# PSUM bank assignment for the input transposes at the start of a two-layer fp32r trunk kernel

A Trainium2 kernel in Tile, reviewed for correctness before it was run.

## The reference

~~~python
import jax, jax.numpy as jnp
from jax import lax
import numpy as np
D_MODEL = 1024
BATCH = 1
SEQ = 512
DEPTH = 2
D_FF = 2816
N_HEADS = 16
N_KV_GROUPS = 2
HEADS_PER_GROUP = N_HEADS // N_KV_GROUPS
HEAD_DIM = 64
CMP_LEN = 32
CMP_STRIDE = 16
CMP_HIDDEN = 256
SEL_LEN = 64
N_SELECT = 16
WINDOW = 512
Q_BLOCK = 128
POOL_WINDOWS = (2, 4, 8, 16)
POOL_GROUP_DIM = 128
POOL_WIDTH = len(POOL_WINDOWS) * POOL_GROUP_DIM
N_BRANCHES = 2
Q_WIDTH = N_HEADS * HEAD_DIM
KV_WIDTH = N_KV_GROUPS * HEAD_DIM
N_NSA_GATES = 3 * N_HEADS
IN_SPLITS = (Q_WIDTH, KV_WIDTH, KV_WIDTH, KV_WIDTH, KV_WIDTH, KV_WIDTH, KV_WIDTH,
             N_NSA_GATES, POOL_WIDTH, N_BRANCHES * D_MODEL)
IN_WIDTH = sum(IN_SPLITS)
RMS_EPS = 1e-6
ALIBI_MAX_BIAS = 8.0
kernel_name = "hybrid_pool_nsa_macaron_gated"
def rmsnorm(x, g):
    xf = x.astype(jnp.float32)
    y = xf * lax.rsqrt(jnp.mean(xf * xf, axis=-1, keepdims=True) + RMS_EPS)
    return (y * g.astype(jnp.float32)).astype(x.dtype)
def swiglu(x, w_gate, w_up, w_down):
    return (jax.nn.silu(x @ w_gate) * (x @ w_up)) @ w_down
def masked_softmax(s, mask):
    s = jnp.where(mask, s.astype(jnp.float32), -1e30)
    s = s - jnp.max(s, axis=-1, keepdims=True)
    p = jnp.where(mask, jnp.exp(s), 0.0)
    return p / jnp.maximum(jnp.sum(p, axis=-1, keepdims=True), 1e-30)
def alibi_slopes():
    h = jnp.arange(1, N_HEADS + 1, dtype=jnp.float32)
    m = jnp.exp2(-ALIBI_MAX_BIAS * h / N_HEADS)
    return m.reshape(N_KV_GROUPS, HEADS_PER_GROUP)
def multiscale_pool(u, w_group, scale):
    B, T, _ = u.shape
    n_g = len(POOL_WINDOWS)
    uf = u.astype(jnp.float32)
    cs = jnp.cumsum(uf, axis=1)
    pos = jnp.arange(T, dtype=jnp.float32)
    outs = []
    for gi, w in enumerate(POOL_WINDOWS):
        c = cs[..., gi * POOL_GROUP_DIM:(gi + 1) * POOL_GROUP_DIM]
        lag = jnp.pad(c, ((0, 0), (w, 0), (0, 0)))[:, :T]
        cnt = jnp.minimum(pos + 1.0, float(w))[None, :, None]
        outs.append((c - lag) / cnt)
    pooled = jnp.stack(outs, axis=2)
    delta = (pooled - uf.reshape(B, T, n_g, POOL_GROUP_DIM)).astype(u.dtype)
    mixed = jnp.einsum('btgc,gcd->btgd', delta, w_group).reshape(B, T, POOL_WIDTH)
    return mixed * scale
def compress_tokens(kv, pos_emb, w1, w2):
    B, T = kv.shape[:2]
    n_cmp = (T - CMP_LEN) // CMP_STRIDE + 1
    idx = jnp.arange(n_cmp)[:, None] * CMP_STRIDE + jnp.arange(CMP_LEN)[None, :]
    blocks = kv[:, idx] + pos_emb[None, None, :, None, :]
    blocks = blocks.transpose(0, 1, 3, 2, 4).reshape(B, n_cmp, N_KV_GROUPS, CMP_LEN * HEAD_DIM)
    return jax.nn.gelu(blocks @ w1) @ w2
def cmp_to_sel_overlap(T):
    n_cmp = (T - CMP_LEN) // CMP_STRIDE + 1
    n_sel = T // SEL_LEN
    cs = np.arange(n_cmp)[:, None] * CMP_STRIDE
    ss = np.arange(n_sel)[None, :] * SEL_LEN
    ov = np.clip(np.minimum(cs + CMP_LEN, ss + SEL_LEN) - np.maximum(cs, ss), 0, None) / CMP_LEN
    return jnp.asarray(ov, dtype=jnp.float32)
def nsa_attention(q, k_cmp, v_cmp, k_slc, v_slc, k_win, v_win, gates):
    B, T = q.shape[:2]
    n_cmp = k_cmp.shape[1]
    n_sel = T // SEL_LEN
    n_top = min(N_SELECT, n_sel)
    slopes = alibi_slopes()[None, :, :, None, None]
    overlap = cmp_to_sel_overlap(T)
    cmp_end = jnp.arange(n_cmp) * CMP_STRIDE + CMP_LEN - 1
    kb = k_slc.reshape(B, n_sel, SEL_LEN, N_KV_GROUPS, HEAD_DIM).transpose(0, 3, 1, 2, 4)
    vb = v_slc.reshape(B, n_sel, SEL_LEN, N_KV_GROUPS, HEAD_DIM).transpose(0, 3, 1, 2, 4)
    kw_pad = jnp.pad(k_win, ((0, 0), (WINDOW, 0), (0, 0), (0, 0)))
    vw_pad = jnp.pad(v_win, ((0, 0), (WINDOW, 0), (0, 0), (0, 0)))
    gather = jax.vmap(jax.vmap(lambda blk, ix: blk[ix]))
    sel_ids = jnp.arange(n_sel)
    n_sel_keys = n_top * SEL_LEN
    def query_block(c):
        q0 = c * Q_BLOCK
        t = q0 + jnp.arange(Q_BLOCK)
        qc = lax.dynamic_slice_in_dim(q, q0, Q_BLOCK, axis=1)
        gc = lax.dynamic_slice_in_dim(gates, q0, Q_BLOCK, axis=1)
        dist_c = (t[:, None] - cmp_end[None, :]).astype(jnp.float32)
        s = jnp.einsum('bqghd,bngd->bghqn', qc, k_cmp) - slopes * dist_c
        p_cmp = masked_softmax(s, dist_c >= 0)
        o_cmp = jnp.einsum('bghqn,bngd->bqghd', p_cmp.astype(v_cmp.dtype), v_cmp)
        score = jnp.einsum('bghqn,nj->bgqj', p_cmp, overlap)
        cur = t // SEL_LEN
        valid = sel_ids[None, :] * SEL_LEN <= t[:, None]
        forced = valid & ((sel_ids[None, :] == 0) | (sel_ids[None, :] == cur[:, None])
                          | (sel_ids[None, :] == cur[:, None] - 1))
        score = jnp.where(forced, jnp.inf, jnp.where(valid, score, -jnp.inf))
        _, idx = lax.top_k(score, n_top)
        ks = gather(kb, idx).reshape(B, N_KV_GROUPS, Q_BLOCK, n_sel_keys, HEAD_DIM)
        vs = gather(vb, idx).reshape(B, N_KV_GROUPS, Q_BLOCK, n_sel_keys, HEAD_DIM)
        kpos = (idx[..., None] * SEL_LEN + jnp.arange(SEL_LEN)).reshape(B, N_KV_GROUPS, Q_BLOCK, n_sel_keys)
        dist_s = (t[None, None, :, None] - kpos)[:, :, None]
        s = jnp.einsum('bqghd,bgqkd->bghqk', qc, ks) - slopes * dist_s.astype(jnp.float32)
        p = masked_softmax(s, dist_s >= 0)
        o_slc = jnp.einsum('bghqk,bgqkd->bqghd', p.astype(vs.dtype), vs)
        kw = lax.dynamic_slice_in_dim(kw_pad, q0, WINDOW + Q_BLOCK, axis=1)
        vw = lax.dynamic_slice_in_dim(vw_pad, q0, WINDOW + Q_BLOCK, axis=1)
        wpos = q0 - WINDOW + jnp.arange(WINDOW + Q_BLOCK)
        dist_w = t[:, None] - wpos[None, :]
        mask_w = (dist_w >= 0) & (dist_w < WINDOW) & (wpos[None, :] >= 0)
        s = jnp.einsum('bqghd,bkgd->bghqk', qc, kw) - slopes * dist_w.astype(jnp.float32)
        p = masked_softmax(s, mask_w)
        o_win = jnp.einsum('bghqk,bkgd->bqghd', p.astype(vw.dtype), vw)
        return gc[..., 0:1] * o_cmp + gc[..., 1:2] * o_slc + gc[..., 2:3] * o_win
    out = lax.map(query_block, jnp.arange(T // Q_BLOCK))
    return out.transpose(1, 0, 2, 3, 4, 5).reshape(B, T, N_HEADS * HEAD_DIM)
def setup_inputs(seed: int = 0) -> dict:
    key = jax.random.key(seed)
    ks = jax.random.split(key, 24)
    def dense(k, shape, fan_in):
        return jax.random.normal(k, shape, jnp.float32) * (fan_in ** -0.5)
    def gain(k, shape):
        return 1.0 + 0.01 * jax.random.normal(k, shape, jnp.float32)
    L = DEPTH
    return {
        "x": jax.random.normal(ks[0], (BATCH, SEQ, D_MODEL), jnp.float32),
        "ffn1_norm": gain(ks[1], (L, D_MODEL)),
        "ffn1_w_gate": dense(ks[2], (L, D_MODEL, D_FF), D_MODEL),
        "ffn1_w_up": dense(ks[3], (L, D_MODEL, D_FF), D_MODEL),
        "ffn1_w_down": dense(ks[4], (L, D_FF, D_MODEL), D_FF),
        "mix_norm": gain(ks[5], (L, D_MODEL)),
        "w_in": dense(ks[6], (L, D_MODEL, IN_WIDTH), D_MODEL),
        "cmp_pos": 0.1 * jax.random.normal(ks[7], (L, CMP_LEN, HEAD_DIM), jnp.float32),
        "cmp_k_w1": dense(ks[8], (L, CMP_LEN * HEAD_DIM, CMP_HIDDEN), CMP_LEN * HEAD_DIM),
        "cmp_k_w2": dense(ks[9], (L, CMP_HIDDEN, HEAD_DIM), CMP_HIDDEN),
        "cmp_v_w1": dense(ks[10], (L, CMP_LEN * HEAD_DIM, CMP_HIDDEN), CMP_LEN * HEAD_DIM),
        "cmp_v_w2": dense(ks[11], (L, CMP_HIDDEN, HEAD_DIM), CMP_HIDDEN),
        "pool_w": dense(ks[12], (L, len(POOL_WINDOWS), POOL_GROUP_DIM, POOL_GROUP_DIM), POOL_GROUP_DIM),
        "pool_scale": 1.0 + 0.1 * jax.random.normal(ks[13], (L, POOL_WIDTH), jnp.float32),
        "w_branch_pool": dense(ks[14], (L, POOL_WIDTH, D_MODEL), POOL_WIDTH),
        "w_branch_nsa": dense(ks[15], (L, Q_WIDTH, D_MODEL), Q_WIDTH),
        "w_out": dense(ks[16], (L, D_MODEL, D_MODEL), D_MODEL),
        "ffn2_norm": gain(ks[17], (L, D_MODEL)),
        "ffn2_w_gate": dense(ks[18], (L, D_MODEL, D_FF), D_MODEL),
        "ffn2_w_up": dense(ks[19], (L, D_MODEL, D_FF), D_MODEL),
        "ffn2_w_down": dense(ks[20], (L, D_FF, D_MODEL), D_FF),
        "final_norm": gain(ks[21], (D_MODEL,)),
    }
def reference(x, ffn1_norm, ffn1_w_gate, ffn1_w_up, ffn1_w_down, mix_norm, w_in, cmp_pos,
              cmp_k_w1, cmp_k_w2, cmp_v_w1, cmp_v_w2, pool_w, pool_scale, w_branch_pool,
              w_branch_nsa, w_out, ffn2_norm, ffn2_w_gate, ffn2_w_up, ffn2_w_down, final_norm):
    B, T, _ = x.shape
    split_points = list(np.cumsum(IN_SPLITS)[:-1])
    q_scale = HEAD_DIM ** -0.5
    for l in range(DEPTH):
        x = x + 0.5 * swiglu(rmsnorm(x, ffn1_norm[l]), ffn1_w_gate[l], ffn1_w_up[l], ffn1_w_down[l])
        h = rmsnorm(x, mix_norm[l])
        proj = h @ w_in[l]
        (q, kc, vc, ksl, vsl, kwn, vwn, g_nsa, u_pool, g_merge) = jnp.split(proj, split_points, axis=-1)
        kv_shape = (B, T, N_KV_GROUPS, HEAD_DIM)
        q = (q * q_scale).reshape(B, T, N_KV_GROUPS, HEADS_PER_GROUP, HEAD_DIM)
        k_cmp = compress_tokens(kc.reshape(kv_shape), cmp_pos[l], cmp_k_w1[l], cmp_k_w2[l])
        v_cmp = compress_tokens(vc.reshape(kv_shape), cmp_pos[l], cmp_v_w1[l], cmp_v_w2[l])
        nsa_gates = jax.nn.sigmoid(g_nsa).reshape(B, T, N_KV_GROUPS, HEADS_PER_GROUP, 3)
        o_nsa = nsa_attention(q, k_cmp, v_cmp, ksl.reshape(kv_shape), vsl.reshape(kv_shape),
                              kwn.reshape(kv_shape), vwn.reshape(kv_shape), nsa_gates)
        o_pool = multiscale_pool(u_pool, pool_w[l], pool_scale[l])
        g_pool, g_attn = jnp.split(jax.nn.sigmoid(g_merge), 2, axis=-1)
        merged = g_pool * (o_pool @ w_branch_pool[l]) + g_attn * (o_nsa @ w_branch_nsa[l])
        x = x + merged @ w_out[l]
        x = x + 0.5 * swiglu(rmsnorm(x, ffn2_norm[l]), ffn2_w_gate[l], ffn2_w_up[l], ffn2_w_down[l])
    return rmsnorm(x, final_norm)
_drawn_inputs = setup_inputs
def setup_inputs(seed=0):
    import zlib
    import numpy as np
    out = dict(_drawn_inputs(seed))
    spreads = {}
    factors = {'ffn1_norm': 8.0,
     'mix_norm': 7.584,
     'cmp_pos': 2.876,
     'ffn2_norm': 8.0,
     'final_norm': 5.479}
    for name, (base, spread) in spreads.items():
        noise = np.random.default_rng([zlib.crc32(name.encode()), seed]).standard_normal(out[name].shape)
        drawn = base * np.exp(spread * noise) if base else spread * noise
        out[name] = __import__('jax').numpy.asarray(drawn.astype(out[name].dtype))
    for name, factor in factors.items():
        out[name] = (out[name] * factor).astype(out[name].dtype)
    return out
~~~

## The kernel before

This version deadlocked:

~~~text
DeadlockException: Deadlock detected!
Tile Kc_12346 (needed by I-12347, InstMemset from kernel.py::400) is waiting for a slot of tag 'Kc' (without tag= or offset=, a tile's tag is its name) of pool 'sb' (bufs=2); all of that tag's slots are held by Kc_3228, Kc_3234.
Tile ps_pt_153 (needed by I-154, InstMatmult from kernel.py::704) is waiting for a slot of tag 'pt' of pool 'ps' (bufs=2); all of that tag's slots are held by ps_pt_117, ps_pt_144.
Tile wr_455 (needed by I-456, InstDMACopy from kernel.py::71) is waiting for a slot of tag 'wr' (without tag= or offset=, a tile's tag is its name) of pool 'sb' (bufs=3); all of that tag's slots are held by wr_197, wr_387, wr_91.
If the tiles on a line above must be live at the same time, raise bufs= for their tag or give some of them another tag.
  line 775, in kernel: with tile.TileContext(nc) as tc:
~~~

~~~python
from contextlib import ExitStack
import numpy as np
import concourse.bacc as _bacc
import concourse.bass as bass
import concourse.tile as tile
from concourse import mybir
from concourse.bass_utils import run_bass_kernel_spmd
from concourse.masks import make_identity
F32 = mybir.dt.float32
F32R = mybir.dt.float32r
AF = mybir.ActivationFunctionType
ALU = mybir.AluOpType
AX = mybir.AxisListType
P = 128
T = 512
TB = T // P
D = 1024
ND = D // P
DEPTH = 2
NFF = 2816 // P
H = 16
G = 2
DH = 64
NCMP = 31
EPS = 1e-6
MASKED = 1e30
OFF_KC, OFF_KS, OFF_KW, OFF_GATE = 1024, 1280, 1536, 1792
OFF_POOL, OFF_GP, OFF_GA = 1840, 2352, 3376
SLOPES = [float(np.float32(2.0 ** (-(h + 1) / 2))) for h in range(H)]
BANKS = {"mm": 2, "sc": 3, "pt": 2, "pv": 1}
FF_CHUNKS = ((0, 8), (8, 8), (16, 6))
ROWS = {"ffn1_norm": 0, "mix_norm": 16, "ffn2_norm": 32, "final_norm": 48,
        "pool_scale": 56, "cmp_pos": 64}
N_ROWS = 96
def f32(ap):
    return ap.bitcast(F32)
def bc(ap, axis, n):
    return ap.unsqueeze(axis).broadcast_to(
        list(ap.shape[:axis]) + [n] + list(ap.shape[axis:])
    )
class Trunk:
    def __init__(self, ctx, tc, io):
        self.tc, self.nc, self.io = tc, tc.nc, io
        self.dx = {}
        self.sb = ctx.enter_context(tc.tile_pool(name="sb", bufs=1))
        self.ps = ctx.enter_context(
            tc.tile_pool(name="ps", bufs=2, space=bass.MemoryType.PSUM)
        )
        self.dr = ctx.enter_context(
            tc.tile_pool(name="dr", bufs=1, space=bass.MemoryType.DRAM)
        )
    def unit(self, tag, bufs, dt=F32, name=None, shape=(P, T)):
        return self.sb.tile(list(shape), dt, tag=tag, bufs=bufs, name=name or tag)
    def whole(self, shape, name, bufs=1):
        n = int(np.prod(shape[1:]))
        t = self.unit(name, bufs, F32, name, (P, -(-n // 64) * 64))[:, :n]
        return t if len(shape) == 2 else t.rearrange("p (a b) -> p a b", a=shape[1])
    def s(self, name="s"):
        return self.unit("s", 5, F32, name)
    def pr(self, name="pr"):
        return self.unit("pr", 5, F32R, name)
    def big(self, dt, name):
        return self.unit("A", 3, dt, name, (P, 8, T))
    def sm(self, w, name="sm"):
        return self.unit("sm", 12, F32, name, (P, w))
    def bank(self, tag):
        return self.ps.tile([P, T], F32, tag=tag, bufs=BANKS[tag], name="ps_" + tag)
    def load(self, src, kt, cols):
        raw = self.unit("wr", 3, F32, "wr", (P, 2048))
        v = raw[:, : kt * cols].rearrange("p (k c) -> p k c", k=kt)
        self.nc.sync.dma_start(v, src.rearrange("(k p) c -> p k c", p=P))
        return v
    def wsplit(self, v):
        a, b = v.shape[1], v.shape[2]
        out = []
        for nm in ("wh", "wl"):
            t = self.unit("w", 6, F32R, nm, (P, 1024))
            out.append(t[:, : a * b].rearrange("p (a b) -> p a b", a=a))
        hi, lo = out
        self.split(hi, lo, v)
        return hi, lo
    def split(self, hi, lo, src):
        self.nc.scalar.activation(hi, src, AF.Copy)
        self.nc.vector.tensor_sub(lo, src, f32(hi))
    def mm3(self, out, terms, first=True, last=True):
        n = len(terms)
        for i, (lh, ll, rh, rl) in enumerate(terms):
            self.nc.tensor.matmul(out, lh, rh, start=first and i == 0, stop=False)
            self.nc.tensor.matmul(out, lh, rl, start=False, stop=False)
            self.nc.tensor.matmul(out, ll, rh, start=False,
                                  stop=last and i == n - 1)
    def proj(self, tag, w, act):
        out = self.bank(tag)
        hi, lo = w
        self.mm3(
            out,
            [(hi[:, k], lo[:, k], act[k][0], act[k][1]) for k in range(hi.shape[1])],
        )
        return out
    def constants(self):
        nc, io = self.nc, self.io
        const = self.whole
        self.ident = const((P, P), "ident")
        make_identity(nc, self.ident)
        self.ones = const((P, P), "ones")
        nc.vector.memset(self.ones, 1.0)
        small = const((P, 64), "small")
        self.mhalf, self.qcol, self.block = (small[:, a:b] for a, b in ((0, 4), (4, 12), (12, 14)))
        nc.vector.memset(self.mhalf, -0.5)
        self.cols = const((P, N_ROWS), "cols")
    def load_columns(self, names):
        nc, io = self.nc, self.io
        rows = self.s("rows")[:, :P]
        r0 = min(ROWS[nm] for nm in names)
        n = 0
        for nm in names:
            src = io[nm]
            if nm == "cmp_pos":
                src = src.rearrange("l (a b) c -> (l a) (b c)", b=2)
            elif nm == "final_norm":
                src = src.rearrange("(k c) -> k c", c=P)
            else:
                src = src.rearrange("l (k c) -> (l k) c", c=P)
            r = ROWS[nm] - r0
            n = max(n, r + src.shape[0])
            nc.scalar.dma_start(rows[r : r + src.shape[0]], src)
        pt = self.bank("pv")
        nc.tensor.transpose(pt[:, :n], rows[:n], self.ident[:n, :n])
        nc.vector.tensor_copy(self.cols[:, r0 : r0 + n], pt[:, :n])
    def constants2(self):
        nc = self.nc
        const = self.whole
        self.dist = const((P, T), "dist")
        nc.gpsimd.iota(self.dist, pattern=[[-1, T]], base=384, channel_multiplier=1,
                       allow_small_or_imprecise_dtypes=True)
        nc.gpsimd.affine_select(out=self.dist, in_=self.dist, pattern=[[-1, T]],
                                compare_op=ALU.is_ge, fill=MASKED, base=384,
                                channel_multiplier=1)
        self.distc = const((P, T), "distc")
        for j in range(4):
            sl = self.distc[32 * j : 32 * j + 32]
            nc.gpsimd.iota(sl, pattern=[[1, T]], base=-31, channel_multiplier=-16,
                           allow_small_or_imprecise_dtypes=True)
            nc.gpsimd.affine_select(out=sl, in_=sl, pattern=[[1, T]],
                                    compare_op=ALU.is_ge, fill=MASKED, base=-31,
                                    channel_multiplier=-16)
        for h in range(H):
            e = h % 2
            nc.gpsimd.memset(self.qcol[e * DH : e * DH + DH, h // 2 : h // 2 + 1],
                             -(DH ** -0.5) / SLOPES[h])
        nc.gpsimd.memset(self.block, 0.0)
        for j in range(4):
            nc.gpsimd.memset(self.block[32 * j : 32 * j + 32, j % 2 : j % 2 + 1], 1.0)
        self.ramp = const((P, 4, 16), "ramp")
        for g in range(4):
            for t in range(2 << g):
                nc.gpsimd.memset(self.ramp[:, g, t : t + 1],
                                 float(np.float32((2 << g) / (t + 1))))
    def gain(self, x, col):
        g = self.cols[:, col : col + 1]
        hi = self.unit("xg", 16, F32R, "xh")
        lo = self.unit("xg", 16, F32R, "xl")
        self.gained = (
            self.nc.scalar.activation(hi, x, AF.Copy, scale=g),
            self.nc.vector.scalar_tensor_tensor(lo, x, g, f32(hi), ALU.mult, ALU.subtract),
        )
        return hi, lo
    def norm_piece(self, d, x, row, split=True):
        nc = self.nc
        if d == 0:
            self.xnext = []
        if split:
            self.xnext.append(self.gain(x, row + d))
        if d == 0:
            self.acc = self.s("acc")
            nc.scalar.activation(self.acc, x, AF.Square)
        else:
            sq = self.s("sq")
            nc.scalar.activation(sq, x, AF.Square)
            nc.vector.tensor_add(self.acc, self.acc, sq)
        if d == ND - 1:
            self.xg, self.inv = self.xnext, None
    def stats(self):
        nc = self.nc
        st = self.bank("pv")
        for tb in range(TB):
            nc.tensor.matmul(st[:, 2 * tb : 2 * tb + 2], self.acc[:, tb * P : tb * P + P],
                             self.ones[:, :2], start=True, stop=True)
        self.inv_rms(st[:, : 2 * TB : 2])
        R = self.inv_rms_rows() if self.xg else None
        self.inv = (self.inv[0], R)
    @property
    def R(self):
        if self.inv is None:
            self.stats()
        return self.inv[1]
    @property
    def rcol(self):
        if self.inv is None:
            self.stats()
        return self.inv[0]
    def inv_rms(self, sums):
        v = self.sm(TB, "v")
        self.nc.vector.tensor_scalar(v, sums, 1.0 / D, EPS, ALU.mult, ALU.add)
        rcol = self.whole((P, TB), "rcol", 2)
        self.nc.gpsimd.tensor_tensor(rcol, v, self.mhalf, op=ALU.pow)
        self.inv = (rcol, None)
    def inv_rms_rows(self):
        nc = self.nc
        dg = self.s("dg").rearrange("p (b c) -> p b c", b=TB)
        nc.vector.tensor_mul(dg, bc(self.ident, 1, TB), bc(self.rcol, 2, P))
        rp = self.bank("pv")
        nc.tensor.matmul(rp, self.ones, dg.rearrange("p b c -> p (b c)"), start=True, stop=True)
        R = self.unit("R", 1, F32, "R")
        nc.vector.tensor_copy(R, rp)
        return R
    def run_steps(self, steps, nxt=0):
        fetches = [i for i, (f, _) in enumerate(steps) if f]
        for i, (_, run) in enumerate(steps):
            while nxt < len(fetches) and (nxt == 0 or fetches[nxt - 1] <= i):
                steps[fetches[nxt]][0]()
                nxt += 1
            run()
    def units(self, src, n, kt, cols, cut, use, rows=False, pre=None):
        steps = []
        per = (kt if rows else cols) // cut
        for b in range(n):
            box = {}
            for u in range(per):
                def fetch(b=b, u=u, box=box):
                    if u == 0:
                        box["raw"] = self.load(src(b), kt, cols)
                    raw, sl = box["raw"], slice(u * cut, u * cut + cut)
                    box[u] = self.wsplit(raw[:, sl] if rows else raw[:, :, sl])
                    if pre:
                        pre(b * per + u)
                def run(b=b, u=u, box=box):
                    use(b * per + u, box.pop(u))
                steps.append((fetch, run))
        return steps
    def ffn(self, wg, wu, wd, on_x):
        nc = self.nc
        steps = []
        for ci, (f0, nf) in enumerate(FF_CHUNKS):
            last = ci == len(FF_CHUNKS) - 1
            st = {"act": []}
            def cols(w, f0=f0):
                return lambda b: w[:, f0 * P + b * 256 : f0 * P + b * 256 + 256]
            def gate(i, w, st=st):
                g = self.proj("sc", w, self.xg)
                z = st[i] = self.s("z")
                nc.vector.tensor_mul(z, g, self.R)
                nc.scalar.activation(z, z, AF.Silu)
            def up(i, w, st=st):
                up = self.proj("pt", w, self.xg)
                if i % 4 == 0:
                    st["t"] = self.big(F32R, "act")
                z, u = st.pop(i), self.s("u")
                nc.vector.tensor_mul(u, up, self.R)
                nc.vector.tensor_mul(u, u, z)
                hi, lo = st["t"][:, i % 4], st["t"][:, 4 + i % 4]
                self.split(hi, lo, u)
                st["act"].append((hi, lo))
            def down(d, w, st=st, last=last):
                o = self.proj("mm", w, st["act"])
                x = self.x[d]
                nc.vector.scalar_tensor_tensor(x, o, 0.5, x, ALU.mult, ALU.add)
                if last:
                    on_x(d, x)
            g = self.units(cols(wg), nf // 2, 8, 256, P, gate)
            u = self.units(cols(wu), nf // 2, 8, 256, P, up)
            for i in range(0, nf, 2):
                steps += g[i : i + 2] + u[i : i + 2]
            steps += self.units(
                lambda b, f0=f0, nf=nf: wd[f0 * P : (f0 + nf) * P, b * 256 : b * 256 + 256],
                4, nf, 256, P, down)
        return steps
    def key_cmp_in(self, j, w):
        p = self.proj("mm", w, self.xg)
        xt = self.unit("pc", 2, F32, "Xc").rearrange("p (g t) -> p g t", g=G)
        for g in range(G):
            for par in range(2):
                rows = slice(g * DH, g * DH + DH)
                self.nc.vector.tensor_mul(xt[par * DH : par * DH + DH, g],
                                          p[rows, par::2], self.R[rows, par::2])
        self.Xc[j] = xt
    def keys(self, br, w):
        nc = self.nc
        p = self.proj("mm", w, self.xg)
        kk = self.s("kk")
        nc.vector.tensor_mul(kk, p, self.R)
        for g in range(G):
            same = slice(g * DH, g * DH + DH)
            other = slice(DH - g * DH, 2 * DH - g * DH)
            src, hi, lo = kk[same], self.KH[g], self.KL[g]
            nc.scalar.activation(hi[same, br], src, AF.Copy)
            nc.vector.tensor_sub(lo[same, br], src, f32(hi[same, br]))
            nc.scalar.activation(hi[other, br], src, AF.Copy)
            nc.vector.tensor_sub(lo[other, br], src, f32(hi[same, br]))
    def values(self, tb):
        nc = self.nc
        p = self.bank("mm")
        blk = slice(tb * P, tb * P + P)
        self.mm3(p[:, :304], [(xh[:, blk], xl[:, blk], self.wvh[:, k, :304],
                               self.wvl[:, k, :304]) for k, (xh, xl) in enumerate(self.xg)])
        pv = p[:, :256].rearrange("p (a c) -> p a c", a=4)
        r = self.rcol[:, tb : tb + 1]
        nc.scalar.activation(self.V[:, tb, :, 0], pv, AF.Copy, scale=r)
        nc.vector.scalar_tensor_tensor(self.V[:, tb, :, 1], pv, r,
                                       f32(self.V[:, tb, :, 0]), ALU.mult, ALU.subtract)
        nc.scalar.activation(self.gates[:, tb], p[:, 256:304], AF.Sigmoid, scale=r)
    def key_value_steps(self, l):
        nc = self.nc
        w_in = self.io["w_in"][l]
        self.Xc = [None, None]
        box = {}
        def fetch_kv(br):
            off = (OFF_KS, OFF_KW)[br]
            if br == 0:
                self.wvh, self.wvl = self.big(F32R, "wvh"), self.big(F32R, "wvl")
            raw = self.load(w_in[:, off : off + 256], 8, 256)
            box[br] = self.wsplit(raw[:, :, :P])
            c = slice(br * P, br * P + P)
            self.split(self.wvh[:, :, c], self.wvl[:, :, c], raw[:, :, P:])
            if br == 1:
                gr = self.s("gr")[:, : 8 * 48].rearrange("p (k c) -> p k c", k=8)
                nc.sync.dma_start(
                    gr, w_in[:, OFF_GATE : OFF_GATE + 48].rearrange("(k p) c -> p k c", p=P))
                self.split(self.wvh[:, :, 256:304], self.wvl[:, :, 256:304], gr)
        def run_kv(br):
            if br == 0:
                self.KH = [self.unit("K", 4, F32R, "KH", (P, 2, T)) for _ in range(G)]
                self.KL = [self.unit("K", 4, F32R, "KL", (P, 2, T)) for _ in range(G)]
            self.keys(br, box.pop(br))
        def run_v(tb):
            if tb == 0:
                self.V = self.unit("V", 1, F32R, "V", (P, TB, 4, 2, DH))
                self.gates = self.unit("gates", 1, F32, "gates", (P, TB, 48))
            self.values(tb)
        steps = self.units(lambda b: w_in[:, OFF_KC : OFF_KC + 256], 1, 8, 256, P, self.key_cmp_in)
        steps += [(lambda br=br: fetch_kv(br), lambda br=br: run_kv(br)) for br in range(2)]
        steps += [(None, lambda tb=tb: run_v(tb)) for tb in range(TB)]
        return steps
    def compress_steps(self, l, which):
        nc, io = self.nc, self.io
        w1 = io[("cmp_k_w1", "cmp_v_w1")[which]][l]
        w2 = io[("cmp_k_w2", "cmp_v_w2")[which]][l]
        pos = self.cols[:, ROWS["cmp_pos"] + 16 * l : ROWS["cmp_pos"] + 16 * l + 16]
        st = {}
        def blocks(i):
            X = self.Xc[which]
            bl = self.s("bl")[:, :256].rearrange("p (k m) -> p k m", k=4)
            nc.vector.memset(bl[:, :, 62:], 0.0)
            b4 = bl[:, :, :62].rearrange("p k (g n) -> p k g n", g=G)
            for g in range(G):
                src = bass.AP(tensor=X.tensor, offset=X[:, g, 4 * i : 4 * i + 1].offset,
                              ap=[list(X.ap[0]), [1, 4], [8, NCMP]])
                nc.vector.tensor_add(b4[:, :, g], src, bc(pos[:, 4 * i : 4 * i + 4], 2, NCMP))
            hl = self.pr("blk").rearrange("p (k r m) -> p k r m", k=4, r=2)
            self.split(hl[:, :, 0], hl[:, :, 1], bl)
            st[i] = hl.rearrange("p k r m -> p k (r m)")
        def use(i, w):
            if i == 0:
                st["hid"] = self.bank("sc")
            bl = st.pop(i)
            for k in range(4):
                for part in range(2):
                    nc.tensor.matmul(st["hid"][:, :256], bl[:, k], w[part][:, k],
                                     start=i + k + part == 0, stop=i == 3 and k == 3 and part == 1)
        steps = self.units(lambda b: w1[b * 1024 : b * 1024 + 1024], 2, 8, 256, 4, use, rows=True,
                           pre=blocks)
        steps.append((None, lambda: self.compress_out(w2, st["hid"], which)))
        return steps
    def compress_out(self, w2, hid, which):
        nc = self.nc
        hs = self.s("hs")[:62, :256]
        nc.scalar.activation(hs, hid[64:126, :256], AF.Copy)
        nc.vector.tensor_add(hs, hid[:62, :256], hs)
        nc.scalar.activation(hs, hs, AF.Gelu_apprx_tanh)
        tp = self.bank("pt")
        for c in range(2):
            nc.tensor.transpose(tp[:, c * 62 : c * 62 + 62], hs[:, c * P : c * P + P],
                                self.ident[:62, :62])
        w2r = self.s("w2r")[:, :128].rearrange("p (c d) -> p c d", c=2)
        nc.sync.dma_start(w2r, w2.rearrange("(c p) d -> p c d", p=P))
        w2h, w2l = self.pr("w2h"), self.pr("w2l")
        if which == 0:
            hh, hl = self.pr("hh")[:, :124], self.pr("hl")[:, :124]
            self.split(hh, hl, tp[:, :124])
            w2h, w2l = (w[:, :256].rearrange("p (c r d) -> p c r d", c=2, r=2)
                        for w in (w2h, w2l))
            self.split(w2h, w2l, bc(w2r, 2, 2))
            kp = self.bank("pv")
            self.mm3(kp[:, :62], [
                (w2h[:, c].rearrange("p r d -> p (r d)"), w2l[:, c].rearrange("p r d -> p (r d)"),
                 hh[:, c * 62 : c * 62 + 62], hl[:, c * 62 : c * 62 + 62]) for c in range(2)])
            self.Kc = []
            for g in range(G):
                kc = self.unit("Kc", 2, F32R, "Kc", (P, 2, 192))
                nc.gpsimd.memset(f32(kc), 0.0)
                for e in range(2):
                    rows, c = slice(e * DH, e * DH + DH), 64 + 32 * e
                    self.split(kc[rows, 0, c : c + NCMP], kc[rows, 1, c : c + NCMP],
                               kp[rows, g * NCMP : g * NCMP + NCMP])
                self.Kc.append(kc)
            return
        hh, hl = (self.pr(n).rearrange("p (a j n) -> p a j n", a=4, j=4) for n in ("hh", "hl"))
        nc.gpsimd.memset(f32(hh), 0.0)
        nc.gpsimd.memset(f32(hl), 0.0)
        src = bc(tp[:, :124].rearrange("p (a n) -> p a n", a=4), 2, 4)
        for a in range(4):
            self.split(hh[:, a, :, :NCMP], hl[:, a, :, :NCMP], src[:, a])
        w2h, w2l = (w[:, :128].rearrange("p (c d) -> p c d", c=2) for w in (w2h, w2l))
        self.split(w2h, w2l, w2r)
        self.Vc = []
        for g in range(G):
            vp = self.bank("pv")
            self.mm3(vp[:, :DH], [
                (hh[:, 2 * c + g].rearrange("p j n -> p (j n)"),
                 hl[:, 2 * c + g].rearrange("p j n -> p (j n)"), w2h[:, c], w2l[:, c])
                for c in range(2)])
            vm = self.s("vm")[:, :128].rearrange("p (j d) -> p j d", j=2)
            nc.vector.tensor_mul(vm, bc(vp[:, :DH], 1, 2), bc(self.block, 2, DH))
            vc = self.unit("Vc", 2, F32R, "Vc", (P, 2, 2, DH))
            self.split(vc[:, :, 0], vc[:, :, 1], vm)
            self.Vc.append(vc)
    def pool_weights(self, l):
        nc = self.nc
        pw = self.s("pw").rearrange("p (g c) -> p g c", g=4)
        nc.sync.dma_start(pw, self.io["pool_w"][l].rearrange("g c d -> c g d"))
        self.pwh, self.pwl = (self.wvh[:, i : i + 4, 384:] for i in (0, 4))
        self.split(self.pwh, self.pwl, pw)
        self.mixed = self.big(F32R, "mixed")
    def pool_unit(self, l, g, w):
        nc = self.nc
        if g == 0:
            self.pool_weights(l)
        p = self.proj("mm", w, self.xg)
        u = self.s("u")
        nc.vector.tensor_mul(u, p, self.R)
        a = u
        for st in range(g + 1):
            sh = 1 << st
            b = self.s("win")
            nc.vector.tensor_copy(b[:, :sh], a[:, :sh])
            nc.vector.tensor_add(b[:, sh:], a[:, sh:], a[:, : T - sh])
            a = b
        n = 2 << g
        nc.vector.tensor_mul(a[:, :n], a[:, :n], self.ramp[:, g, :n])
        nc.vector.scalar_tensor_tensor(a, a, 1.0 / n, u, ALU.mult, ALU.subtract)
        dh, dl = self.pr("dh"), self.pr("dl")
        self.split(dh, dl, a)
        self.delta[g] = (dh, dl)
    def pool_mix(self, l, g):
        nc = self.nc
        dh, dl = self.delta.pop(g)
        p = self.bank("mm")
        self.mm3(p, [(self.pwh[:, g], self.pwl[:, g], dh, dl)])
        sc = self.cols[:, ROWS["pool_scale"] + 4 * l + g : ROWS["pool_scale"] + 4 * l + g + 1]
        hi, lo = self.mixed[:, g], self.mixed[:, 4 + g]
        nc.scalar.activation(hi, p, AF.Copy, scale=sc)
        nc.vector.scalar_tensor_tensor(lo, p, sc, f32(hi), ALU.mult, ALU.subtract)
    def query_unit(self, m, w):
        nc = self.nc
        p = self.proj("mm", w, self.xg)
        qn = self.s("qn")
        nc.vector.scalar_tensor_tensor(qn, p, self.qcol[:, m : m + 1], self.R, ALU.mult, ALU.mult)
        qh, ql = (self.unit("x", 8, F32R, n) for n in ("qh", "ql"))
        self.split(qh, ql, qn)
        self.qs[m] = qh, ql
    def cmp_probs(self, qd):
        nc = self.nc
        kc = self.Kc[qd // 2]
        sp = self.bank("sc")
        self.mm3(sp, [(kc[:, 0, 64 - 64 * e : 192 - 64 * e], kc[:, 1, 64 - 64 * e : 192 - 64 * e],
                       *self.qs[2 * qd + e]) for e in range(2)])
        st = self.s("st")
        nc.vector.tensor_add(st, sp, self.distc)
        tp = self.bank("pt")
        for qb in range(TB):
            nc.tensor.transpose(tp[:, qb * P : qb * P + P], st[:, qb * P : qb * P + P], self.ident)
        t3 = tp.rearrange("p (a n) -> p a n", n=32)
        m = self.sm(16, "mc")
        nc.vector.tensor_reduce(m, t3, axis=AX.X, op=ALU.min)
        nc.vector.tensor_scalar(m, m, 1e20, None, ALU.min)
        e = self.s("ec")
        e3 = e.rearrange("p (a n) -> p a n", n=32)
        nc.vector.tensor_sub(e3, t3, bc(m, 2, 32))
        for j in range(4):
            ej = e3[:, j::4]
            nc.scalar.activation(ej, ej, AF.Exp, scale=-SLOPES[4 * qd + j])
        c = self.sm(16, "cc")
        nc.vector.tensor_reduce(c, e3, axis=AX.X, op=ALU.add)
        nc.vector.tensor_scalar(c, c, 1e-30, None, ALU.max)
        nc.vector.reciprocal(c, c)
        c3 = c.rearrange("p (b j) -> p b j", j=4)
        nc.vector.tensor_mul(c3, c3, self.gates[:, :, 12 * qd : 12 * qd + 12 : 3])
        nc.gpsimd.tensor_mul(e3, e3, bc(c, 2, 32))
        tp = self.bank("pt")
        for qb in range(TB):
            nc.tensor.transpose(tp[:, qb * P : qb * P + P], e[:, qb * P : qb * P + P], self.ident)
        self.pc[qd] = []
        for e in range(2):
            pc = self.unit("pc", 2, F32R, "pc")
            me, other = slice(e * DH, e * DH + DH), slice(DH - e * DH, 2 * DH - e * DH)
            nc.scalar.activation(pc[me], tp[me], AF.Copy)
            nc.vector.tensor_sub(pc[other], tp[me], f32(pc[me]))
            self.pc[qd].append(pc)
    def pair_probs(self, m):
        nc = self.nc
        g, (qh, ql) = m // 4, self.qs.pop(m)
        KH, KL = self.KH[g], self.KL[g]
        heads = []
        for j in range(2):
            h = 2 * m + j
            probs = self.probs[h] = {}
            heads.append((h, probs, self.sm(8, "m"), self.sm(8, "c")))
            for br in range(2):
                i = 4 * (m % 2) + 2 * j + br
                chunk = self.tbuf[i // 3][:, i % 3 * 1280 : i % 3 * 1280 + 1280]
                w = 0
                for qb in range(TB):
                    probs[qb, br] = chunk[:, w : w + P * (qb + 1)]
                    w += P * (qb + 1)
        def scores(qb, brs):
            nk = P * (qb + 1)
            sps = [self.bank("sc")[:, : len(brs) * nk].rearrange("p (r k) -> p r k", r=len(brs))
                   for _ in range(2)]
            for i, (q, K) in enumerate(((qh, KH), (qh, KL), (ql, KH))):
                for j, sp in enumerate(sps):
                    rows = slice(j * DH, j * DH + DH)
                    nc.tensor.matmul(sp, q[rows, qb * P : qb * P + P],
                                     K[rows, brs[0] : brs[-1] + 1, :nk], start=i == 0, stop=i == 2)
            for r, br in enumerate(brs):
                i = 2 * qb + br
                for (h, probs, mi, c), sp in zip(heads, sps):
                    t = probs[qb, br]
                    nc.vector.tensor_tensor_reduce(t, sp[:, r], self.dist[:, T - nk :], SLOPES[h],
                                                   3e38, ALU.add, ALU.min, mi[:, i : i + 1])
                    nc.scalar.activation(t, t, AF.Exp, scale=-1.0, bias=mi[:, i : i + 1],
                                         accum_out=c[:, i : i + 1])
        for qb in range(TB):
            for brs in ((0, 1),) if qb < 2 else ((0,), (1,)):
                scores(qb, brs)
        for h, probs, _, c in heads:
            nc.vector.reciprocal(c, c)
            c3 = c.rearrange("p (b r) -> p b r", r=2)
            nc.vector.tensor_mul(c3, c3, self.gates[:, :, 3 * h + 1 : 3 * h + 3])
            for (qb, br), t in probs.items():
                i = 2 * qb + br
                nc.vector.tensor_scalar(t, t, c[:, i : i + 1], None, ALU.mult)
    def head_out(self, h):
        nc = self.nc
        g, probs = h // 8, self.probs.pop(h)
        ops = []
        for br in range(2):
            for kbs in ((0,), (1,), (2, 3)):
                tp = self.bank("pt")
                w, place = 0, []
                for kb in kbs:
                    place.append((kb, w))
                    for qb in range(kb, TB):
                        nc.tensor.transpose(tp[:, w : w + P],
                                            probs[qb, br][:, kb * P : kb * P + P], self.ident)
                        w += P
                ph, pl = self.pr("ph"), self.pr("pl")
                self.split(ph[:, :w], pl[:, :w], tp[:, :w])
                for kb, w0 in place:
                    n = T - kb * P
                    for pp in (ph, pl):
                        ops.append((self.V[:, kb, 2 * br + g].rearrange("p a d -> p (a d)"),
                                    pp[:, w0 : w0 + n], n))
        ops.append((self.Vc[g][:, h % 2].rearrange("p a d -> p (a d)"),
                    self.pc[h // 4][h % 4 // 2], T))
        out = self.bank("pv")
        for i, (lhsT, rhs, n) in enumerate(ops):
            nc.tensor.matmul(out[:, T - n :], lhsT, rhs, start=i == 0, stop=i == len(ops) - 1)
        tmp = self.s("otmp")
        nc.scalar.activation(tmp[:DH], out[DH:], AF.Copy)
        r = (h % 2) * DH
        if r == 0:
            self.o = self.s("o")
        nc.vector.tensor_add(self.o[r : r + DH], out[:DH], tmp[:DH])
        if r and h < H - 1:
            nc.sync.dma_start(self.dO[h // 2], self.o)
    def mixer(self, l, on_x):
        nc, io = self.nc, self.io
        w_in = io["w_in"][l]
        def scratch(name):
            return self.dr.tile([ND, P, T], F32, tag=f"{name}{l}", name=f"{name}{l}")
        dx, dP, dB, dA, self.dO = (scratch(n) for n in ("dx", "dP", "dB", "dA", "dO"))
        self.dx[l] = dx
        self.qs, self.pc, self.probs, self.delta = {}, {}, {}, {}
        def win(off):
            return lambda b: w_in[:, off + b * 256 : off + b * 256 + 256]
        def gate_to(dst):
            def use(d, w):
                p = self.proj("mm", w, self.xg)
                z = self.s("z")
                nc.vector.tensor_mul(z, p, self.R)
                nc.sync.dma_start(dst[d], z)
            return use
        def branch_pool(i, w):
            mixed = [(self.mixed[:, g], self.mixed[:, 4 + g]) for g in range(4)]
            for j in range(2):
                c = slice(j * P, j * P + P)
                p = self.proj("mm", (w[0][:, :, c], w[1][:, :, c]), mixed)
                z = self.s("bp")
                nc.scalar.activation(z, p, AF.Copy)
                nc.sync.dma_start(dB[2 * i + j], z)
        def pairs(off, use):
            return self.units(win(off), 4, 8, 256, P, use)
        q = pairs(0, self.query_unit)
        gp, ga = pairs(OFF_GP, gate_to(dP)), pairs(OFF_GA, gate_to(dA))
        u = self.units(win(OFF_POOL), 2, 8, 256, P, lambda g, w: self.pool_unit(l, g, w))
        bp = self.units(lambda b: io["w_branch_pool"][l][:, b * T : b * T + T], 2, 4, T, 256,
                        branch_pool)
        steps = self.key_value_steps(l)
        ck, cv = self.compress_steps(l, 0), self.compress_steps(l, 1)
        mix = [(None, lambda g=g: self.pool_mix(l, g)) for g in range(4)]
        steps += [ck[0], u[0], ck[1], u[1], ck[2], mix[0], u[2], ck[3], mix[1], u[3], cv[0],
                  mix[2], q[0], cv[1], ck[4], mix[3], q[1], cv[2], bp[0], cv[3], bp[1], cv[4],
                  bp[2]]
        def start():
            self.tbuf = [self.big(F32, "tbuf").rearrange("p k t -> p (k t)") for _ in range(3)]
        steps += [bp[3], (None, start)]
        fill = [gp[0:1] + q[2:3], gp[1:2] + q[3:4], gp[2:3], gp[3:4],
                gp[4:5] + q[4:5], gp[5:6] + q[5:6], gp[6:7], gp[7:8],
                ga[0:1] + q[6:7], ga[1:2] + q[7:8], ga[2:3], ga[3:4],
                ga[4:5], ga[5:6], ga[6:7], ga[7:8]]
        for h in range(H):
            if h % 4 == 0:
                steps.append((None, lambda h=h: self.cmp_probs(h // 4)))
            if h % 2 == 0:
                steps.append((None, lambda h=h: self.pair_probs(h // 2)))
            if h > 1:
                steps.append((None, lambda h=h: self.head_out(h - 2)))
            steps += fill[h]
        for h in (H - 2, H - 1):
            steps.append((None, lambda h=h: self.head_out(h)))
        oh, merged, streams, nx = [], [], {}, [None] * ND
        box = {}
        dO = self.dO
        def split_out():
            for k in range(ND):
                hi, lo = self.unit("xg", 16, F32R, "oh"), self.unit("xg", 16, F32R, "ol")
                o = self.o
                if k < ND - 1:
                    o = self.unit("x", 8, F32, "ob")
                    nc.sync.dma_start(o, dO[k])
                self.split(hi, lo, o)
                oh.append((hi, lo))
            box["mh"], box["ml"] = self.big(F32R, "mh"), self.big(F32R, "ml")
        steps.append((None, split_out))
        def pre_nsa(d):
            tiles = [self.s(n) for n in ("sA", "sP", "bP")]
            for t, src in zip(tiles, (dA, dP, dB)):
                nc.sync.dma_start(t, src[d])
            for t in tiles[:2]:
                nc.scalar.activation(t, t, AF.Sigmoid)
            nc.gpsimd.tensor_mul(tiles[2], tiles[2], tiles[1])
            streams[d] = tiles
        def branch_nsa(d, w):
            p = self.proj("mm", w, oh)
            sA, _, mP = streams.pop(d)
            nc.vector.tensor_mul(sA, p, sA)
            nc.vector.tensor_add(sA, sA, mP)
            hi, lo = box["mh"][:, d], box["ml"][:, d]
            self.split(hi, lo, sA)
            merged.append((hi, lo))
        def pre_out(d):
            nx[d] = self.unit("x", 8, F32, "x")
            nc.sync.dma_start(nx[d], dx[d])
        def out(d, w):
            p = self.proj("mm", w, merged)
            nc.vector.tensor_add(nx[d], p, nx[d])
            on_x(d, nx[d])
            if d == ND - 1:
                self.x = nx
        def cols(name):
            return lambda b: io[name][l][:, b * 256 : b * 256 + 256]
        steps += self.units(cols("w_branch_nsa"), 4, 8, 256, P, branch_nsa, pre=pre_nsa)
        steps += self.units(cols("w_out"), 4, 8, 256, P, out, pre=pre_out)
        return steps
    def run(self):
        nc, io = self.nc, self.io
        xin = self.big(F32, "xin").rearrange("p k t -> p (k t)").rearrange(
            "p (b c) -> p b c", b=TB)
        self.constants()
        self.load_columns(["ffn1_norm"])
        steps = self.steps()
        for i in range(4):
            nc.sync.dma_start(
                xin[:, :, i * 256 : i * 256 + 256],
                io["x"][0, :, i * 256 : i * 256 + 256].rearrange("(b p) c -> p b c", p=P),
            )
            if i == 1:
                steps[0][0]()
        self.x, self.xg = [], []
        tps = []
        for d in range(ND):
            tp = self.bank(("mm", "sc", "pt", "mm", "sc", "pt", "pt", "pv")[d])
            for tb in range(TB):
                nc.tensor.transpose(tp[:, tb * P : tb * P + P],
                                    xin[:, tb, d * P : d * P + P], self.ident)
            self.xg.append(self.gain(tp, ROWS["ffn1_norm"] + d))
            tps.append(tp)
        ms = self.sm(TB, "ms")
        sq = self.big(F32, "sq").rearrange("p k t -> p (k t)")[:, :D]
        with self.tc.issue_after(self.gained[0].ins), self.tc.issue_after(self.gained[1].ins):
            for d, tp in enumerate(tps):
                xt = self.unit("x", 8, F32, "x")
                if d in (1, 4, 7):
                    nc.scalar.activation(xt, tp, AF.Copy)
                else:
                    nc.vector.tensor_copy(xt, tp)
                self.x.append(xt)
            steps[1][0]()
            for tb in range(TB):
                nc.scalar.activation(sq, xin[:, tb], AF.Square, accum_out=ms[:, tb : tb + 1])
            steps[2][0]()
        self.inv_rms(ms)
        self.inv = (self.inv[0], self.inv_rms_rows())
        self.load_columns(["mix_norm", "ffn2_norm", "final_norm", "pool_scale", "cmp_pos"])
        self.constants2()
        self.run_steps(steps, 3)
        self.stats()
        for d in range(ND):
            g = ROWS["final_norm"] + d
            nc.vector.tensor_scalar(self.x[d], self.x[d], self.cols[:, g : g + 1], None, ALU.mult)
        ot = [self.big(F32, "ot").rearrange("p k t -> p (k t)") for _ in range(2)]
        for tb in range(TB):
            row = ot[tb // 2][:, (tb % 2) * D : (tb % 2) * D + D]
            r = self.rcol[:, tb : tb + 1]
            for i in range(2):
                tp = self.bank(("mm", "sc", "pt", "mm", "sc", "pt", "pt", "mm")[2 * tb + i])
                for j in range(4):
                    nc.tensor.transpose(tp[:, j * P : j * P + P],
                                        self.x[4 * i + j][:, tb * P : tb * P + P], self.ident)
                dst = row[:, i * T : i * T + T]
                if i == 0:
                    nc.scalar.activation(dst, tp, AF.Copy, scale=r)
                else:
                    nc.vector.tensor_scalar(dst, tp, r, None, ALU.mult)
                nc.sync.dma_start(io["out"][0, tb * P : tb * P + P, i * T : i * T + T], dst)
    def steps(self):
        io = self.io
        steps = []
        for l in range(DEPTH):
            final = l == DEPTH - 1
            def to_mix(d, x, l=l):
                self.norm_piece(d, x, ROWS["mix_norm"] + 8 * l)
                self.nc.sync.dma_start(self.dx[l][d], x)
            def to_ffn2(d, x, l=l):
                self.norm_piece(d, x, ROWS["ffn2_norm"] + 8 * l)
            def to_next(d, x, l=l, final=final):
                self.norm_piece(d, x, ROWS["ffn1_norm"] + 8 * (l + 1), split=not final)
            f1, f2 = ([io[f"{n}_w_{m}"][l] for m in ("gate", "up", "down")]
                      for n in ("ffn1", "ffn2"))
            steps += self.ffn(*f1, to_mix) + self.mixer(l, to_ffn2) + self.ffn(*f2, to_next)
        return steps
def trunk(tc, io):
    with ExitStack() as ctx:
        Trunk(ctx, tc, io).run()
def kernel(**inputs):
    arrays = {n: np.ascontiguousarray(a) for n, a in inputs.items()}
    nc = _bacc.Bacc("TRN2", target_bir_lowering=False, num_devices=1)
    io = {
        n: nc.dram_tensor(f"in_{n}_dram", a.shape, mybir.dt.from_np(a.dtype),
                          kind="ExternalInput").ap()
        for n, a in arrays.items()
    }
    io["out"] = nc.dram_tensor("out_0_dram", arrays["x"].shape,
                               mybir.dt.from_np(arrays["x"].dtype), kind="ExternalOutput").ap()
    with tile.TileContext(nc) as tc:
        trunk(tc, io)
    r = run_bass_kernel_spmd(nc, [{f"in_{n}_dram": a for n, a in arrays.items()}], core_ids=[0])
    return r.results[0]["out_0_dram"]
~~~

## The change

The kernel runs both layers of the macaron trunk with fp32r hi/lo split matmuls. In the prologue it transposes the input into eight PSUM banks, takes the gained hi/lo operands straight from PSUM, and only then copies the raw `x` tiles out, behind the last gain through `issue_after`. All eight transposed blocks are therefore live together. The change spreads them over the tags so that the split matches `BANKS`: two `mm`, three `sc`, two `pt` and one `pv`.

~~~diff
--- before.py
+++ after.py
@@ -698,9 +698,9 @@
                 steps[0][0]()
         self.x, self.xg = [], []
         tps = []
         for d in range(ND):
-            tp = self.bank(("mm", "sc", "pt", "mm", "sc", "pt", "pt", "pv")[d])
+            tp = self.bank(("mm", "sc", "pt", "mm", "sc", "pt", "sc", "pv")[d])
             for tb in range(TB):
                 nc.tensor.transpose(tp[:, tb * P : tb * P + P],
                                     xin[:, tb, d * P : d * P + P], self.ident)
             self.xg.append(self.gain(tp, ROWS["ffn1_norm"] + d))
~~~

## The check

The check is the build for the chip, then a run in the instruction-level simulator with its race detector on. The run must end, and the outputs must be finite and agree with the reference within bounds. The ways it can end:

A. it passes
B. a data race: two accesses to the same memory (SBUF, PSUM or DRAM) that nothing orders, a PSUM bank conflict among them
C. a semaphore race: a wait that different increments can meet, or an increment or clear that is not ordered with a wait and can change what the wait sees
D. deadlock or hang: instructions wait on each other for ever, whether the build finds the cycle, the simulator stops, or the run times out
E. NaN or inf turns up in an output or on the way
F. wrong values: finite, but they differ from the reference by more than the check allows
G. a read of memory that was never written or still holds another tile's data, or an access out of bounds
H. the build refuses the kernel: no space, an operand or instruction that the hardware rules do not allow, or a check of the builder such as low-precision accumulation
I. the chip stops the program with an error

## The review, before the run

**Prologue banks (the changed line).** Each `tp` is read by `self.gain(tp, ...)` and again by the copy `xt <- tp`. The copies sit inside `issue_after(self.gained[0].ins)` and `issue_after(self.gained[1].ins)`, where `gained` is the pair from d = 7. No bank is freed until d = 7 has been transposed and gained, so eight banks must be live at once.
- The old list needed three `pt` against `BANKS["pt"] = 2`. Transpose d = 6 waited on copies that waited on gain 7, which is the reported cycle.
- The new list uses `mm` at d = 0, 3; `sc` at 1, 4, 6; `pt` at 2, 5; `pv` at 7. That is 2/3/2/1, equal to `BANKS`, and eight banks of 2 KiB fill PSUM exactly.
- `pv` is used earlier by `load_columns(["ffn1_norm"])`, but its `tensor_copy` into `cols` frees it without needing any `tp`.
- `inv_rms_rows` and the second `load_columns` take `pv` after copy 7, which depends on neither.

**Other prologue slots.** `x` uses 8 of 8, `xg` 16 of 16, and `A` holds `xin` and `sq`, 2 of 3. `wr` holds two loads of 3, and `w` three splits, 6 of 6. The `Kc` and `wr` lines in the old report were later work queued behind the stall, not separate cycles.

**`pt` at two bufs elsewhere (least trusted place).** `cmp_probs(qd)` fills two `pc` tiles of a tag with two bufs, and it is traced before `head_out(4qd-2)` and `head_out(4qd-1)`, which still read `pc[qd-1][1]`.
- The second `tp` therefore holds one `pt` bank until `head_out(4qd-1)` finishes.
- Both `head_out` calls still have one `pt` bank. Each of their `tp` tiles is released by its split into `pr`.
- `head_out` creates twelve `pr` tiles against five. The `out` matmuls for the first groups depend only on their own `ph`/`pl`, so they can run early and release slots.
- `pv` passes from one head to the next. Nothing in this chain needs the waiting `pc` tile, so it is slow but acyclic.

**`sc` at three.** `scores` takes two banks at a time, released by `tensor_tensor_reduce`. The two `hid` tiles overlap between `cv[0]` and `ck[4]`, using two of three. FFN gates use one at a time.

**Other slot chains.**
- `delta[3]` plus four `pr` tiles in `ck[4]` would be six of five, but `mix[3]` does not depend on `ck[4]`.
- `qs` stays within the 8 `x` tiles; pairs 0 and 1 free theirs before `q[4]` and `q[5]`.
- `pre_nsa(1)` on top of `sA0`, `bP0` and the last `o` waits only for `split_out`.
- `wvh`, `wvl` and `mixed` are finished by `bp[3]`, before `tbuf`.

**Pair scores.** For qb < 2, two branches of at most 256 keys fill at most 512 columns. For qb = 2 and 3 there is one branch of 384 or 512. The two heads use rows 0–63 and 64–127 and write different banks, each with its own `start`. This respects the one-bank rule and the accumulation-flag rule on the Trainium skill's PSUM page. Chunks of 1280 at `i // 3`, `i % 3` stay below 3840 of 4096 columns.

**Masks and indices.** `dist[:, T - nk:]` gives 128·qb + p − k. Compressed slot n = 31 is always masked because t − 527 < 0. Fully masked rows are clipped at 1e20 and give zeros, not NaN. Eight selection blocks and a window of 512 at T = 512 make both branches fully causal, as in the reference.

**Uninitialised reads.** `kc`, `hh` and `hl` are memset; both halves of `pc` are written; `bl[:, :, 62:]` is zeroed. All 80 rows of the second `load_columns` are loaded.

**Races.** Tile orders the on-chip and DRAM scratch accesses. No manual semaphore is touched.

**Numerics.** Three-term hi/lo products are used in `mm3`, and the bank change moves no arithmetic.

A 0.83, B 0.02, C 0.01, D 0.06, E 0.01, F 0.03, G 0.01, H 0.02, I 0.01

Forecast: A

## The result

The version produced NaN or inf.

~~~text
NonfiniteError: dO0_83 has 65536 nan elements, 100%
~~~

## The repair

A later version passed the same check. Against the failing version:

~~~diff
--- before.py
+++ after.py
@@ -588,7 +588,7 @@
         w_in = io["w_in"][l]
         def scratch(name):
             return self.dr.tile([ND, P, T], F32, tag=f"{name}{l}", name=f"{name}{l}")
-        dx, dP, dB, dA, self.dO = (scratch(n) for n in ("dx", "dP", "dB", "dA", "dO"))
+        dx, dP, dB, dA, dO = (scratch(n) for n in ("dx", "dP", "dB", "dA", "dO"))
         self.dx[l] = dx
         self.qs, self.pc, self.probs, self.delta = {}, {}, {}, {}
         def win(off):
@@ -623,6 +623,7 @@
                   bp[2]]
         def start():
             self.tbuf = [self.big(F32, "tbuf").rearrange("p k t -> p (k t)") for _ in range(3)]
+            self.dO = dO
         steps += [bp[3], (None, start)]
         fill = [gp[0:1] + q[2:3], gp[1:2] + q[3:4], gp[2:3], gp[3:4],
                 gp[4:5] + q[4:5], gp[5:6] + q[5:6], gp[6:7], gp[7:8],
@@ -640,7 +641,6 @@
             steps.append((None, lambda h=h: self.head_out(h)))
         oh, merged, streams, nx = [], [], {}, [None] * ND
         box = {}
-        dO = self.dO
         def split_out():
             for k in range(ND):
                 hi, lo = self.unit("xg", 16, F32R, "oh"), self.unit("xg", 16, F32R, "ol")
~~~

## Which parts matter

Each of these was run through the same check:

- only the part of the repair at lines 626 to 626 (from `steps += [bp[3], (None, start)]`) of the failing version: passed the check

## Why

**The fault.** `steps()` builds the step list for both layers before any step runs. `run` calls `steps = self.steps()` near its top, and the loop `for l in range(DEPTH):` calls `self.mixer(l, to_ffn2)` once per layer. Apart from three fetches that `run` calls in the prologue, the steps emit their instructions from `self.run_steps(steps, 3)` on.

Each `mixer` call executes this line at build time:

`dx, dP, dB, dA, self.dO = (scratch(n) for n in ("dx", "dP", "dB", "dA", "dO"))`

The first four names are locals, so the closures of that call keep their own layer's tiles. The fifth is one attribute on the `Trunk` object. `mixer(0)` sets it to tile `dO0`, and `mixer(1)` then overwrites it with `dO1`. When the first step runs, `self.dO` is already `dO1` and stays so.

The writer looks the tile up late, when its step runs. `head_out` has `nc.sync.dma_start(self.dO[h // 2], self.o)`, so layer 0 stores its head pairs into `dO1`.

The reader looked it up early. `dO = self.dO` ran inside `mixer(0)`, before `mixer(1)` existed, so layer 0's `split_out` reads `dO0` through `nc.sync.dma_start(o, dO[k])`.

No line ever writes `dO0`. The simulator fills unwritten memory with NaN. One read `dO[k]` covers P × T = 128 × 512 = 65536 elements, which is the count in the message, and all of them are NaN: "dO0_83 has 65536 nan elements, 100%". The report is of a tile named `dO0`, the layer-0 scratch.

`split_out` reads seven such slabs, k = 0 to 6. Slab 7 is taken from `self.o` in SBUF and is not affected. In layer 1 the attribute and the local name the same tile, so that layer would have been consistent.

**The bank change.** It did not cause this. The same `self.dO` lines stand in the version that deadlocked, where the build stopped before any simulation. The new build got past the slot cycle, and the older fault became visible.

**The repair.** The line that cures it is `self.dO = dO` inside `start()`. `start` is a step of its own layer, run after `bp[3]` and before the layer's first `head_out`. It therefore points the attribute at that layer's tile at the time the writes are emitted. All of layer 0's `head_out` steps precede layer 1's `start`. The run of that part alone passed, and this is a cure: writer and reader now name the same tile.

The other two hunks make `dO` a plain local and drop `dO = self.dO`. They are tidying; the part run shows they are not needed. With those two hunks and without the line in `start`, nothing would set `self.dO`, so `head_out` would fail in Python (not run).

**Not settled.** The message does not say which k was read first.

## On a chip

It would do harm on a chip: layer 0's attention branch would take seven of its eight head pairs from DRAM scratch that the kernel never wrote, so its result would not depend on those heads at all. This rests on the code; nothing shown says what such DRAM holds on a chip, so whether the result would be finite is open.

## The review in hindsight

The gap is in the paragraph on uninitialised reads. The line "Tile orders the on-chip and DRAM scratch accesses." was not wrong, but ordering says nothing about whether the write in `head_out` and the read in `split_out` touch the same tile, and no other part of the review asked that.

The paragraph on uninitialised reads listed `kc`, `hh`, `hl`, `pc`, `bl` and the column rows, all on-chip. It paired no DRAM scratch tensor with its writer, and E got 0.01.

Reading would have shown it. Of the five scratch tiles, `dP`, `dB` and `dA` are written and read through closures, and `dx` is kept per layer in `self.dx[l]`. Only `dO` goes through a single attribute, and `steps()` calls `mixer` for both layers before `run_steps`. Evaluating `self.dO` at layer 0's first `head_out` gives `dO1`, while the captured local gives `dO0`.

The review's account of the banks, 2/3/2/1 against `BANKS`, is borne out in that the build no longer deadlocked. Much of the attention went to that cycle and to slots, and the version before had stopped at the build, so its run had tested none of its data flow.

## What to carry to other kernels

Where a kernel builds closures for all layers first and runs them later, check every object attribute set at build time: a late lookup sees the last layer's value unless a step has set the attribute again, while an early local copy sees its own. For each DRAM scratch tensor, name the writer and the reader and evaluate both handles at the moment their steps run, for the first layer as well as the last. When a change removes a deadlock found at build, treat everything behind it as never having been simulated.
